# A change to a kernel

A Trainium2 kernel in Tile. Each change is traced through the code before it is run; then its result is given, and at the end why.

## The inputs

From the reference program:

~~~python
D_MODEL = 2048
BATCH = 1
SEQ = 512
DEPTH = 1
CHUNK = 64
N_BRANCH = 3
EPS = 1e-6
HG_DK = 128
HG_DV = 128
HG_WIDTH = D_MODEL // 2
HG_HEADS = HG_WIDTH // HG_DK
HG_VWIDTH = HG_HEADS * HG_DV
S5_WIDTH = D_MODEL // 2
S5_GROUP = 16
S5_GROUPS = S5_WIDTH // S5_GROUP
S5_STATE = 64
FOX_DH = 128
FOX_WIDTH = D_MODEL // 2
FOX_HEADS = FOX_WIDTH // FOX_DH
Q_BLOCK = 128
IN_SIZES = (HG_WIDTH, HG_WIDTH, HG_VWIDTH, HG_VWIDTH,
            S5_WIDTH, S5_WIDTH,
            FOX_WIDTH, FOX_WIDTH, FOX_WIDTH, FOX_HEADS, FOX_WIDTH,
            N_BRANCH * D_MODEL)
IN_WIDTH = sum(IN_SIZES)
kernel_name = 'hybrid_hgrn2_s5_fox_gated_merge'
_drawn_inputs = setup_inputs
def setup_inputs(seed: int = 0) -> dict:
    key = jax.random.key(seed)
    ks = jax.random.split(key, 24)
    f32 = jnp.float32
    nrm = lambda k, shape, s: jax.random.normal(k, shape, f32) * s
    n_idx = jnp.arange(S5_STATE, dtype=f32)
    return {
        'x': nrm(ks[0], (BATCH, SEQ, D_MODEL), 1.0),
        'norm_g': 1.0 + nrm(ks[1], (DEPTH, D_MODEL), 0.02),
        'w_in': nrm(ks[2], (DEPTH, D_MODEL, IN_WIDTH), D_MODEL ** -0.5),
        'b_gate': nrm(ks[3], (DEPTH, N_BRANCH * D_MODEL), 0.02),
        'fox_bf': jax.random.uniform(ks[4], (DEPTH, FOX_HEADS), f32, 1.0, 4.0),
        'hg_lb': nrm(ks[5], (DEPTH, HG_WIDTH), 0.1),
        'hg_norm_g': 1.0 + nrm(ks[6], (DEPTH, HG_VWIDTH), 0.02),
        's5_a_re': -0.5 + nrm(ks[7], (DEPTH, S5_GROUPS, S5_STATE), 0.01),
        's5_a_im': math.pi * n_idx + nrm(ks[8], (DEPTH, S5_GROUPS, S5_STATE), 0.01),
        's5_log_dt': jax.random.uniform(ks[9], (DEPTH, S5_GROUPS), f32, math.log(1e-3), math.log(1e-1)),
        's5_b_re': nrm(ks[10], (DEPTH, S5_GROUPS, S5_STATE, S5_GROUP), (2 * S5_GROUP) ** -0.5),
        's5_b_im': nrm(ks[11], (DEPTH, S5_GROUPS, S5_STATE, S5_GROUP), (2 * S5_GROUP) ** -0.5),
        's5_c_re': nrm(ks[12], (DEPTH, S5_GROUPS, S5_GROUP, S5_STATE), (2 * S5_STATE) ** -0.5),
        's5_c_im': nrm(ks[13], (DEPTH, S5_GROUPS, S5_GROUP, S5_STATE), (2 * S5_STATE) ** -0.5),
        's5_d': nrm(ks[14], (DEPTH, S5_WIDTH), 1.0),
        's5_w_glu': nrm(ks[15], (DEPTH, S5_WIDTH, 2 * S5_WIDTH), S5_WIDTH ** -0.5),
        'w_br_a': nrm(ks[16], (DEPTH, HG_VWIDTH, D_MODEL), HG_VWIDTH ** -0.5),
        'w_br_b': nrm(ks[17], (DEPTH, S5_WIDTH, D_MODEL), S5_WIDTH ** -0.5),
        'w_br_c': nrm(ks[18], (DEPTH, FOX_WIDTH, D_MODEL), FOX_WIDTH ** -0.5),
        'w_out': nrm(ks[19], (DEPTH, D_MODEL, D_MODEL), D_MODEL ** -0.5),
        'final_g': 1.0 + nrm(ks[20], (D_MODEL,), 0.02),
    }
def setup_inputs(seed=0):
    import zlib
    import numpy as np
    out = dict(_drawn_inputs(seed))
    spreads = {}
    factors = {'norm_g': 3.586,
     'b_gate': 8.0,
     'hg_norm_g': 24.294,
     's5_a_re': 64.0,
     's5_a_im': 64.0,
     's5_log_dt': 64.0,
     's5_b_re': 64.0,
     's5_b_im': 64.0,
     's5_c_re': 64.0,
     's5_c_im': 64.0,
     'final_g': 8.252}
    for name, (base, spread) in spreads.items():
        noise = np.random.default_rng([zlib.crc32(name.encode()), seed]).standard_normal(out[name].shape)
        drawn = base * np.exp(spread * noise) if base else spread * noise
        out[name] = __import__('jax').numpy.asarray(drawn.astype(out[name].dtype))
    for name, factor in factors.items():
        out[name] = (out[name] * factor).astype(out[name].dtype)
    return out
~~~

## The kernel

This version passes the check below. Parts that the changes do not touch are left out, as marked.

~~~python
import math
from contextlib import ExitStack
import concourse.bass as bass
import concourse.tile as tile
from concourse import mybir
from concourse._compat import with_exitstack
F32 = mybir.dt.float32
F32R = mybir.dt.float32r
BF16 = mybir.dt.bfloat16
I32 = mybir.dt.int32
U8 = mybir.dt.uint8
AF = mybir.ActivationFunctionType
ALU = mybir.AluOpType
MULT, ADD, SUB, MAX, MIN = ALU.mult, ALU.add, ALU.subtract, ALU.max, ALU.min
P = 128
T = 512
NT = T // P
D = 2048
KD = D // P
W = 1024
KW = W // P
H = 8
EPS = 1e-6
CHUNK = 64
NCH = T // CHUNK
K2, T2 = KD // 2, T // 2
LEVELS = (1, 2, 4, 8, 16, 32, 64)
NPAIR = 32
QP = 4
NQ = NPAIR // QP
L = 4
NC = T // L
AHEAD = 200
NEG = -1.0e30
MAGIC = 12582912.0
# ... lines 36 to 41 left out
PI_CLAMP = 3.1415925
GELU_S = math.sqrt(2.0 / math.pi)
@with_exitstack
def hybrid_kernel(ctx: ExitStack, tc: tile.TileContext, a: dict, out: bass.AP, dbg=None):
    nc = tc.nc
    V, S, G, TE = nc.vector, nc.scalar, nc.gpsimd, nc.tensor
    tt, ts, stt = V.tensor_tensor, V.tensor_scalar, V.scalar_tensor_tensor
    const = ctx.enter_context(tc.tile_pool(name="const", bufs=1))
    wp = ctx.enter_context(tc.tile_pool(name="wp", bufs=2))
    ps = ctx.enter_context(tc.tile_pool(name="ps", bufs=4, space=bass.MemoryType.PSUM))
    sm = ctx.enter_context(tc.tile_pool(name="sm", bufs=4, space=bass.MemoryType.PSUM))
    def acc(name):
        return ps.tile([P, 512], F32, tag="acc", name=name)
    def small(name):
        return sm.tile([P, 512], F32, tag="small", name=name)
    def load_const(key, shape, dt=F32, pool=const):
        t = pool.tile(shape, dt, name=key + "_t")
        nc.gpsimd.dma_start(t, a[key])
        return t
    early = {}
    def split(src, hi, lo):
        S.copy(hi, src)
        tt(lo, src, hi.bitcast(F32), SUB)
    def stream(key, g, k0, nk, n, dst=None):
        if (key, g, k0) in early:
            return early.pop((key, g, k0))
        with tc.high_priority(offset=AHEAD):
            raw = wp.tile([P, nk, n], F32, tag="wraw", name="wraw", bufs=3)
            nc.sync.dma_start(raw, a[key][g][:, k0 * n:(k0 + nk) * n].rearrange("p (k n) -> p k n", k=nk))
            if dst is None:
                hi = wp.tile([P, nk, n], F32R, tag="whi", name="whi", bufs=2)
                lo = wp.tile([P, nk, n], F32R, tag="wlo", name="wlo", bufs=2)
# ... lines 74 to 76 left out
        return hi, lo
    def mm3(o, wh, wl, mh, ml, first, last, swap=False):
        if swap:
            wh, wl, mh, ml = mh, ml, wh, wl
        for i, (l_, r_) in enumerate(((wh, mh), (wh, ml), (wl, mh))):
            TE.matmul(o, l_, r_, start=first and i == 0, stop=last and i == 2)
    def proj_cm(key, g, nk_all, mh, ml, mk=acc, n=256, order=None):
        step = 1024 // n
        outs = [mk(f"{key}{g}_{c}") for c in range(n // P)]
        order = order or range(0, nk_all, step)
        for k0 in order:
            hi, lo = stream(key, g, k0, step, n)
            for c, o in enumerate(outs):
                cs = slice(c * P, (c + 1) * P)
                for k in range(step):
                    mm3(o, hi[:, k, cs], lo[:, k, cs], mh(k0 + k), ml(k0 + k),
                        k0 == order[0] and k == 0, k0 == order[-1] and k == step - 1)
        return outs
    def proj_tm(key, g, nk_all, sh, sl, n, mk=acc, step=4):
        outs = [mk(f"{key}{g}_{t}") for t in range(NT)]
        for k0 in range(0, nk_all, step):
            hi, lo = stream(key, g, k0, step, n)
            for t, o in enumerate(outs):
                for k in range(step):
                    mm3(o[:, :n], hi[:, k, :], lo[:, k, :], sh(k0 + k, t), sl(k0 + k, t),
                        k0 + k == 0, k0 + k == nk_all - 1, swap=True)
        return outs
    def rsqrt(pool, o, x, n):
        r = pool.tile([P, n], F32, tag="rsq_r", name="rsq_r")
        t = pool.tile([P, n], F32, tag="rsq_t", name="rsq_t")
        S.activation(r, x, AF.Ln)
        S.activation(r, r, AF.Exp, scale=-0.5)
        tt(t, r, r, MULT)
        tt(t, t, x, MULT)
        ts(t, t, -0.5, 1.5, MULT, ADD)
        tt(o, r, t, MULT)
    def cmul(o_r, o_i, a_r, a_i, b_r, b_i, t1, t2):
        tt(t1, a_r, b_r, MULT)
        tt(t2, a_i, b_i, MULT)
        tt(o_r, t1, t2, SUB)
        tt(t1, a_r, b_i, MULT)
        tt(t2, a_i, b_r, MULT)
        tt(o_i, t1, t2, ADD)
    def use_ln_exp():
        tc.keep_in_program_order(S.preload_act_table_set("natural_log_exp_and_others"))
    ident = const.tile([P, P], F32, name="ident")
    nc.scalar.dma_start(ident, a["c_ident"])
    ones = const.tile([P, P], F32, name="ones")
    V.memset(ones, 1.0)
    use_ln_exp()
    L_, R_ = "left", "right"
    def pool(name, side):
        cm = tc.tile_pool(name=name, bufs=1, side=side)
        return cm.__enter__(), lambda: cm.__exit__(None, None, None)
    par = const.tile([P, 3, NPAIR], F32, name="par")
    nc.scalar.dma_start(par, a["s5_par"])
    dcol = const.tile([32, NPAIR], F32, name="dcol")
    nc.scalar.dma_start(dcol, a["s5_dskip"])
    bg = const.tile([P, 3, KD], F32, name="bg")
    nc.scalar.dma_start(bg, a["b_gate"])
    hp = ctx.enter_context(tc.tile_pool(name="hp", bufs=1))
    dp = ctx.enter_context(tc.tile_pool(name="dp", bufs=1, space=bass.MemoryType.DRAM))
    hT_hi = hp.tile([P, KD, T], F32R, tag="h0", name="hT_hi")
    hT_lo = hp.tile([P, KD, T], F32R, tag="h1", name="hT_lo")
    tf, end_tf = pool("tf", R_)
    T_hi = [tf.tile([P, K2, T2], F32R, name=f"T_hi{i}") for i in range(4)]
    T_lo = [tf.tile([P, K2, T2], F32R, name=f"T_lo{i}") for i in range(4)]
    xp, end_xp = pool("xp", R_)
    ng = const.tile([P, KD], F32, name="ng")
    xs = [xp.tile([P, D], F32, name=f"x{t}") for t in range(NT)]
    with tc.high_priority():
        for t in range(NT):
            nc.sync.dma_start(xs[t], a["x"][t * P:(t + 1) * P, :])
    nc.scalar.dma_start(ng, a["norm_g"])
    for t in range(NT):
        sq = T_lo[3].rearrange("p k t -> p (k t)")
        ss = xp.tile([P, 1], F32, name="ss", bufs=2)
        rs = xp.tile([P, 1], F32, name="rs", bufs=2)
        S.activation(sq, xs[t], AF.Square, accum_out=ss)
        ts(ss, ss, 1.0 / D, EPS, MULT, ADD)
        rsqrt(xp, rs, ss, 1)
        ts(xs[t], xs[t], rs, None, MULT)
    for k in (0, K2):
        raw = wp.tile([P, 4, 256], F32, tag="wraw", name="wraw", bufs=3)
        tc.keep_in_program_order(nc.sync.dma_start(
            raw, a["w_sg"][0][:, k * 256:(k + 4) * 256].rearrange("p (k n) -> p k n", k=4)))
        hi = wp.tile([P, 4, 256], F32R, tag="whi", name="whi", bufs=2)
        lo = wp.tile([P, 4, 256], F32R, tag="wlo", name="wlo", bufs=2)
        split(raw, hi, lo)
        early["w_sg", 0, k] = hi, lo
    for k0 in range(K2):
        hf = []
        for k in (k0, k0 + K2):
            pt = small("pt")
            for t in range(NT):
                TE.transpose(pt[:, t * P:(t + 1) * P], xs[t][:, k * P:(k + 1) * P], ident)
            hi = S.activation(hT_hi[:, k], pt, AF.Copy, scale=ng[:, k:k + 1])
            lo = stt(hT_lo[:, k], pt, ng[:, k:k + 1], hT_hi[:, k].bitcast(F32), MULT, SUB)
            if k == 0:
                tc.keep_in_program_order(hi)
                tc.keep_in_program_order(lo)
            f = xp.tile([P, T], F32, tag="hf", name="hf", bufs=2)
            S.activation(f, pt, AF.Copy, scale=ng[:, k:k + 1])
            hf.append(f)
        b11, b12, b21, b22 = (f[:, i * T2:(i + 1) * T2] for f in hf for i in range(2))
        t1, t2, t3, t4 = ts_ = [xp.tile([P, T2], F32, name=f"t{i}") for i in range(4)]
        for o, x, y in ((t1, b12, b11), (t3, b22, b12), (t2, b22, t1), (t4, t2, b21)):
            G.tensor_tensor(o, x, y, SUB)
        for i, t_ in enumerate(ts_):
            S.copy(T_hi[i][:, k0], t_)
            tt(T_lo[i][:, k0], t_, T_hi[i][:, k0].bitcast(F32), SUB)
    end_xp()
    ts(bg, bg, 0.5, None, MULT)
    def hh(k):
        return hT_hi[:, k, :]
    def hl(k):
        return hT_lo[:, k, :]
    def hth(k, t):
        return hT_hi[:, k, t * P:(t + 1) * P]
    def htl(k, t):
        return hT_lo[:, k, t * P:(t + 1) * P]
    kept = {}
    sw, end_sw = pool("sw", R_)
    def keep(key, g, t_):
        d = kept[key, g] = dp.tile([P, 2, T], F32, name=f"keep_{key}{g}")
        nc.scalar.dma_start(d.rearrange("p i t -> p (i t)"), t_)
    def fetch(pl, key, g, i=None, tag="kept", bufs=2):
        with tc.high_priority(offset=AHEAD):
            t_ = pl.tile([P, 2, T] if i is None else [P, T], F32, tag=tag, name=tag, bufs=bufs)
            nc.gpsimd.dma_start(t_, kept[key, g] if i is None else kept[key, g][:, i])
        return t_
    def silu2(key, g, z, o=None):
        o = o or sw.tile([P, 2, T], F32, tag="z", name="z", bufs=2)
        for c in range(2):
            th = sw.tile([P, T], F32, name="th")
            S.activation(th, z[c], AF.Tanh, scale=0.5)
            stt(o[:, c], th, 1.0, z[c], ADD, MULT)
        keep(key, g, o.rearrange("p c t -> p (c t)"))
    def gate(n, g, z):
        for c in range(2):
            d = 2 * g + c
            S.activation(z[:, c], z[:, c], AF.Tanh, scale=0.5, bias=bg[:, "abc".index(n), d:d + 1])
        keep("mg" + n, g, z.rearrange("p c t -> p (c t)"))
    count = {"form": 0, "prod": 0}
    def strassen(key, g, n=256, slots=False):
        def bh(j, l):
            ks, tl_ = slice(j * K2, (j + 1) * K2), slice(l * T2, (l + 1) * T2)
            return hT_hi[:, ks, tl_], hT_lo[:, ks, tl_]
        a_ = {}
        gt = G.tensor_tensor
        def raw(i, j):
            if j not in a_:
                a_[j] = t_ = sw.tile([P, K2 * 256], F32, name="raw", bufs=3)
                if n == 256:
                    nc.sync.dma_start(t_, a[key][g][:, j * K2 * 256:(j + 1) * K2 * 256])
                    t_ = t_.rearrange("p (k i n) -> p i k n", i=2, n=P)
                else:
                    t_ = t_.rearrange("p (i k n) -> p i k n", i=2, n=P)
                    for b in range(2):
                        nc.sync.dma_start(t_[:, b], a[key][2 * g + b][:, j * K2 * P:(j + 1) * K2 * P]
                                          .rearrange("p (k n) -> p k n", n=P))
                a_[j] = t_
            return a_[j][:, i]
        def sum_(n, x, y, op, o=None):
            a_[n] = wp.tile([P, K2, P], F32, tag="wraw", name=n, bufs=3) if o is None else o
            gt(a_[n], x, y, op)
        def form(n):
            if n == "s2":
                sum_("s1", raw(1, 0), raw(1, 1), ADD)
                sum_("s2", a_["s1"], raw(0, 0), SUB)
            elif n == "s3":
                sum_("s3", raw(0, 0), raw(1, 0), SUB)
            elif n == "s4":
                sum_("s4", raw(0, 1), a_["s2"], SUB, a_["s2"])
            src = raw(*n) if isinstance(n, tuple) else a_[n]
            pl = sw if count["form"] % 3 == 2 else wp
            count["form"] += 1
            nb = 1 if pl is sw else 2
            hi = pl.tile([P, K2, P], F32R, tag="whi", name="whi", bufs=nb)
            lo = pl.tile([P, K2, P], F32R, tag="wlo", name="wlo", bufs=nb)
            split(src, hi, lo)
            return hi, lo
        def prod(n, b):
            with tc.high_priority(offset=AHEAD):
                hi, lo = form(n)
            count["prod"] += 1
            o = (acc if count["prod"] % 2 else small)("r")[:, :T2]
            for k in range(K2):
                mm3(o, hi[:, k], lo[:, k], b[0][:, k], b[1][:, k], k == 0, k == K2 - 1)
            return o
        def tf_(i):
            return T_hi[i], T_lo[i]
        def half(nm):
            return sw.tile([P, T2], F32, tag=nm, name=nm)
        p1, u2, u3 = half("p1"), half("u2"), half("u3")
        o = sw.tile([P, 2, T], F32, tag="z", name="z", bufs=2)
        def end(i, l, x, y, op):
            if slots:
                d = o[:, i].rearrange("p (t c) -> p c t", t=L)[:, l * (NC // 2):(l + 1) * (NC // 2)]
                x, y = (v.rearrange("p (c t) -> p c t", t=L) for v in (x, y))
            else:
                d = o[:, i, l * T2:(l + 1) * T2]
            tt(d, x, y, op)
        S.copy(p1, prod((0, 0), bh(0, 0)))
        tt(u2, p1, prod("s2", tf_(1)), ADD)
        end(0, 0, p1, prod((0, 1), bh(1, 0)), ADD)
# ... lines 283 to 286 left out
        end(1, 1, u3, r, ADD)
        end(1, 0, u3, prod((1, 1), tf_(3)), SUB)
        end(0, 1, u4, prod("s4", bh(1, 1)), ADD)
        return o
    for g in range(KW // 2):
        if g < 3:
            silu2("sg", g, proj_cm("w_sg", g, KD, hh, hl, order=(0, 8, 4, 12)))
        else:
            z = strassen("w_sg", g)
            silu2("sg", g, [z[:, 0], z[:, 1]], z)
    for n in "cba":
        for g in range(KD // 2):
            gate(n, g, strassen("w_mg" + n, g))
    for key in ("hf", "hq", "hg", "fg", "su"):
        for g in range(KW // 2):
            z = strassen("w_" + key, g, 256 if key == "su" else P, slots=key == "su")
            if key in ("hg", "fg"):
                silu2(key, g, [z[:, 0], z[:, 1]], z)
            else:
                keep(key, g, z.rearrange("p c t -> p (c t)"))
    end_sw()
    end_tf()
    def s5_gen(sp, y_s):
        N = NPAIR
        def tl(nm, shape=None, **kw):
            return sp.tile(shape or [P, N], F32, name=nm, **kw)
        Z = [tl(f"Z{i}", [P, QP, L, 2, 16]) for i in range(2)]
        CA = [tl(f"CA{i}", [P, QP, L + 1, 2, 16]) for i in range(2)]
        TZ = tl("TZ", [P, QP, L, 32])
        EX = [tl(f"EX{i}", [P, QP, NC + 1]) for i in range(2)]
        for z in Z + CA + [TZ] + EX:
            G.memset(z, 0.0)
        ar, ai, ld = par[:, 0, :], par[:, 1, :], par[:, 2, :]
        n_, r_, p_, t_ = tl("n_"), tl("r_"), tl("p_"), tl("t_")
        k_ = sp.tile([P, N], I32, name="k_")
        def exp_exact(o, x):
            ts(r_, x, -300.0, 300.0, MAX, MIN)
            ts(n_, r_, LOG2E, MAGIC, MULT, ADD)
            ts(n_, n_, MAGIC, None, SUB)
            stt(r_, n_, -LN2_HI, r_, MULT, ADD)
            stt(r_, n_, -LN2_LO, r_, MULT, ADD)
            ts(p_, r_, 1.0 / 5040, None, MULT)
            for c in (720, 120, 24, 6, 2, 1):
                stt(p_, p_, 1.0 / c, r_, ADD, MULT)
            ts(p_, p_, 1.0, None, ADD)
            for i in range(2):
                ts(t_, n_, -126.0, 127.0, MAX, MIN)
                tt(n_, n_, t_, SUB)
                ts(k_, t_, 127.0, 8388608.0, ADD, MULT)
                tt(o if i else p_, p_, k_.bitcast(F32), MULT)
        dt_, mag, ang = tl("dt_"), tl("mag"), tl("ang")
        exp_exact(dt_, ld)
# ... lines 339 to 356 left out
        t1, t2 = tl("t1"), tl("t2")
# ... lines 358 to 377 left out
        NU = 7
        u_r, u_i = tl("u_r", [P, NU, N]), tl("u_i", [P, NU, N])
        w_r, w_i, v_r, v_i = tl("w_r"), tl("w_i"), tl("v_r"), tl("v_i")
        def unit(o_r, o_i, x_r, x_i):
            tt(t1, x_r, x_r, MULT)
            tt(t2, x_i, x_i, MULT)
            tt(t1, t1, t2, ADD)
            ts(t1, t1, -0.5, 1.5, MULT, ADD)
            tt(o_r, x_r, t1, MULT)
            tt(o_i, x_i, t1, MULT)
# ... lines 388 to 395 left out
        def su(q):
            U = tl("U", [P, QP, NC], bufs=2)
            z = kept["su", q // 2][:, q % 2].rearrange("(j r) (t c) -> t r j c", j=QP, t=L)
            for t in range(L):
                nc.gpsimd.dma_start(U[32 * (L - 1 - t):32 * (L - t)], z[t])
            return U
        def out_(q, ga):
            pt = small("s5yt")
            for t in range(L):
                TE.transpose(pt[:, t * P:(t + 1) * P], ga[:, t * P:(t + 1) * P], ident)
            S.activation(y_s[:, q].rearrange("p (c t) -> p t c", t=L),
                         pt.rearrange("p (t c) -> p t c", t=L), AF.Copy, scale=0.5)
        TA, TB = tl("TA", [P, QP, NC]), tl("TB", [P, QP, NC])
        def tables(q):
# ... lines 410 to 438 left out
            PH = [tl(f"PH{i}", [P, QP, NC]) for i in range(2)]
# ... lines 440 to 453 left out
        def matrices(q):
            js = slice(q * QP, (q + 1) * QP)
            VIN = [tl(f"VIN{i}", [P, QP, P]) for i in range(2)]
# ... lines 457 to 477 left out
        for q in range(NQ + 1):
# ... lines 479 to 485 left out
            VIN = matrices(q)
# ... lines 487 to 493 left out
            WV = [tl(f"WV{i}", [P, QP, NC]) for i in range(2)]
# ... lines 495 to 520 left out
    def fox_gen(fp, c_s):
        tri = load_const("c_tri", [P, P], pool=fp)
        cmask = load_const("c_cmask", [P, P], pool=fp)
        cmask_bf = fp.tile([P, P], BF16, name="cmask_bf")
        ident_bf = fp.tile([P, P], BF16, name="ident_bf")
        V.tensor_copy(cmask_bf, cmask)
        V.tensor_copy(ident_bf, ident)
        bf = fp.tile([P, H], F32, name="bf")
        nc.gpsimd.dma_start(bf, a["fox_bf"].partition_broadcast(P))
        scale = float(P) ** -0.5
        def values(p):
            v_ps = proj_tm("w_fv", p, KD, hth, htl, 258)
            v_s = fp.tile([P, NT, 256], F32, name="v_s", bufs=2)
            fx = fp.tile([P, NT, 2], F32, name="fx")
# ... lines 535 to 537 left out
            ls, z, z2, pl = (fp.tile([P, NT, 2], F32, name=n, bufs=2) for n in ("ls", "lz", "lz2", "lp"))
# ... lines 539 to 550 left out
            lsp = fp.tile([P, NT, 2], F32, name="lsp", bufs=2)
# ... lines 552 to 556 left out
        def queries(h):
            q_ps, = proj_cm("w_fq", h, KD, hh, hl, n=P)
            q_s = fp.tile([P, T], F32, name="q_s", bufs=2)
            S.activation(q_s, q_ps, AF.Copy, scale=scale)
            return q_s
        def keys(h):
            k_ps, = proj_cm("w_fk", h, KD, hh, hl, n=P)
            k_s = fp.tile([P, T], F32, name="k_s", bufs=2)
            S.copy(k_s, k_ps)
            return k_s
# ... lines 567 to 572 left out
        for h in range(H):
# ... lines 574 to 576 left out
            if i == 0:
# ... lines 578 to 581 left out
                ct = fp.tile([P, NT, 2], F32, name="ct")
                V.tensor_copy(ct, pc[:, 0:8].rearrange("p (t h) -> p t h", h=2))
            dg = fp.tile([P, NT, P], F32, name="dg")
# ... lines 585 to 587 left out
            pr = [fp.tile([P, (t + 1) * P], F32, name=f"pr{t}") for t in range(NT)]
            mx = fp.tile([P, NT], F32, name="mx")
            sums = fp.tile([P, NT], F32, name="sums")
# ... lines 591 to 613 left out
            PT = [fp.tile([P, T - j * P], F32, name=f"PT{j}") for j in range(NT)]
# ... lines 615 to 628 left out
    def hgrn_gen(gp, a_s):
        reset = load_const("c_reset", [P, T], pool=gp)
        lm = gp.tile([P, len(LEVELS), P], U8, name="lm")
        for n0 in (0, 4):
            n = min(4, len(LEVELS) - n0)
            lmf = gp.tile([P, T], F32, tag="X", name="lmf", bufs=3)
# ... lines 635 to 638 left out
        lb, tmp, a_lb, l1m, dlm = (gp.tile([P, H], F32, name=n) for n in ("lb", "lbt", "a_lb", "l1m", "dlm"))
# ... lines 640 to 649 left out
        S.activation(l1m, lb, AF.Ln, scale=-1.0, bias=1.0)
        tt(dlm, l1m, a_lb, SUB)
        def t5(nm, **kw):
            return gp.tile([P, T], F32, tag=nm, name=nm, **kw)
        def decays(h):
# ... lines 655 to 668 left out
            F = t5("F", bufs=2)
            V.tensor_tensor_scan(F, reset, ls, 0.0, MULT, ADD)
            return k, F
        ts(hng, hng, 0.5, None, MULT)
        def queries(h):
            return fetch(gp, "hq", h // 2, h % 2, tag="q")
        def gates(h):
            return fetch(gp, "hg", h // 2, h % 2, tag="gs")
        nxt = decays(0), queries(0), gates(0)
        for h in range(H):
# ... lines 679 to 682 left out
            more = h + 1 < H
            if more:
                kF = decays(h + 1)
            ST = gp.tile([P, NT, P], F32, name="ST", bufs=2)
            pd = small("hpd")
            for t in range(NT):
                sl = slice(t * P, (t + 1) * P)
                TE.matmul(pd[:, sl], k[:, sl], q[:, sl], start=True, stop=True)
            tt(ST, pd.rearrange("p (t s) -> p t s", t=NT),
               ident.unsqueeze(1).to_broadcast([P, NT, P]), MULT)
            def level(n, X):
                pl = small("hpl")
                for t in range(NT):
                    sl = slice(t * P, (t + 1) * P)
                    TE.matmul(pl[:, sl], X[:, sl], X[:, sl], start=True, stop=True)
                V.copy_predicated(ST, lm[:, n, :].unsqueeze(1).to_broadcast([P, NT, P]),
                                  pl.rearrange("p (t s) -> p t s", t=NT))
            for n, b in enumerate(LEVELS[:-1]):
                nb = T // (2 * b)
                X, E = t5("X", bufs=3), t5("E", bufs=2)
                v = lambda t_: t_.rearrange("p (n h b) -> p n h b", h=2, b=b)
                Fv, Xv, Ev = v(F), v(X), v(E)
                mid = Fv[:, :, 0, b - 1:b].to_broadcast([P, nb, b])
                tt(Ev[:, :, 0], mid, Fv[:, :, 0], SUB)
                tt(Ev[:, :, 1], Fv[:, :, 1], mid, SUB)
                S.activation(E, E, AF.Exp)
                tt(Xv[:, :, 0], Ev[:, :, 0], v(k)[:, :, 0], MULT)
                tt(Xv[:, :, 1], Ev[:, :, 1], v(q)[:, :, 1], MULT)
                level(n, X)
                if n == 2 and more:
                    q_ = queries(h + 1)
            if more:
                g_ = gates(h + 1)
            yield
            c3 = lambda t_: t_.rearrange("p (c s) -> p c s", s=CHUNK)
            F3 = c3(F)
            eL = gp.tile([P, NCH, 1], F32, name="eL")
            S.activation(eL, F3[:, :, CHUNK - 1:], AF.Exp)
            Kd, Qd, X = t5("X", bufs=3), t5("X", bufs=3), t5("E", bufs=2)
            tt(c3(Kd), F3[:, :, CHUNK - 1:].to_broadcast([P, NCH, CHUNK]), F3, SUB)
            S.activation(Kd, Kd, AF.Exp)
            S.activation(Qd, F, AF.Exp)
            tt(Kd, Kd, k, MULT)
            tt(Qd, Qd, q, MULT)
            v = lambda t_: t_.rearrange("p (n h s) -> p n h s", h=2, s=CHUNK)
            V.tensor_copy(v(X)[:, :, 0], v(Kd)[:, :, 0])
            V.tensor_copy(v(X)[:, :, 1], v(Qd)[:, :, 1])
# ... lines 730 to 733 left out
            for c, o in ((3, 2), (7, 6)):
                ts(Q3[:, c], Q3[:, c], eL[:, o], None, MULT)
            po = small("hpo")
            for j in (0, 2):
                TE.matmul(po[:, j * P:(j + 1) * P], Kd[:, j * P:(j + 1) * P],
                          Qd[:, (j + 1) * P:(j + 2) * P], start=True, stop=True)
            S1 = gp.tile([P, 2, P], F32, name="S1")
            S.copy(S1, po.rearrange("p (n h s) -> p n h s", h=2, s=P)[:, :, 0])
            ee = gp.tile([P, 2, 1], F32, name="ee")
            tt(ee[:, 0], eL[:, 2], eL[:, 3], MULT)
            tt(ee[:, 1], eL[:, 4], eL[:, 5], MULT)
            KQ = t5("X", bufs=3)
# ... lines 746 to 751 left out
            ts(Q2[:, P:], Qd[:, 384:512], ee[:, 1], None, MULT)
            p2 = small("hp2")
            for j in range(2):
                TE.matmul(p2[:, j * 256:(j + 1) * 256], K2[:, j * P:(j + 1) * P], Q2, start=True, stop=True)
            S2 = gp.tile([P, 2, 2, P], F32, name="S2")
            S.copy(S2, p2.rearrange("p (j i s) -> p j i s", j=2, i=2))
            def blk(s_, t):
                if t == s_:
                    return ST[:, t]
                if t == s_ + 1 and s_ != 1:
                    return S1[:, s_ // 2]
                return S2[:, s_, t - 2]
            pout = small("hpout")
            for t in range(NT):
                for s_ in range(t + 1):
                    TE.matmul(pout[:, t * P:(t + 1) * P], blk(s_, t), v_s[:, s_, i * P:(i + 1) * P],
                              start=s_ == 0, stop=s_ == t)
            if more:
                nxt = kF, q_, g_
            sq, o_s = t5("E", bufs=2), t5("E", bufs=2)
            ss = gp.tile([P, NT], F32, name="oss")
            rs = gp.tile([P, NT], F32, name="ors")
            for t in range(NT):
                sl = slice(t * P, (t + 1) * P)
                S.activation(sq[:, sl], pout[:, sl], AF.Square, accum_out=ss[:, t:t + 1])
            ts(ss, ss, 1.0 / P, EPS, MULT, ADD)
            rsqrt(gp, rs, ss, NT)
            tt(o_s.rearrange("p (t s) -> p t s", t=NT), pout.rearrange("p (t s) -> p t s", t=NT),
               rs.unsqueeze(2).to_broadcast([P, NT, P]), MULT)
            pt = small("hpt")
            for t in range(NT):
                sl = slice(t * P, (t + 1) * P)
                TE.transpose(pt[:, sl], o_s[:, sl], ident)
            stt(a_s[:, h], pt, hng[:, hc], gs, MULT, MULT)
            yield
    cy, end_cy = pool("cy", L_)
    c_s = cy.tile([P, KW, T], F32, tag="s0", name="c_s")
    y_s = cy.tile([P, KW, T], F32, tag="s1", name="y_s")
    def hgrn_values(p):
        v_ps = proj_tm("w_hi", p, KD, hth, htl, 256)
        v_s = wp.tile([P, NT, 256], F32, tag="wraw", name="hv", bufs=3)
        for t in range(NT):
            S.copy(v_s[:, t], v_ps[t][:, 0:256])
        keep("hi", p, v_s.rearrange("p t n -> p (t n)"))
    fp, end_fp = pool("fox", L_)
    sp, end_sp = pool("s5", R_)
    s5, fox = s5_gen(sp, y_s), fox_gen(fp, c_s)
    for o in "fsfsf" + "fsffsffsfs" * H:
        next(s5 if o == "s" else fox, None)
    for g in (fox, s5):
        for _ in g:
            pass
    end_sp()
    end_fp()
    def split_branch(o, src):
        for k in range(KW):
            split(src[:, k], o[:, 0, k], o[:, 1, k])
        return lambda k: o[:, 0, k], lambda k: o[:, 1, k]
    def branch():
        return hp.tile([P, 2, KW, T], F32R, tag="h0", name="branch")
    def merge(pl, key, bh, bl, first=False):
        for g in range(KD // 2):
            th = fetch(pl, "mg" + key, g)
            b_ps = proj_cm("w_br" + key, g, KW, bh, bl)
            for c in range(2):
                d = 2 * g + c
                stt(th[:, c], th[:, c], 1.0, b_ps[c], ADD, MULT)
                if first:
                    S.activation(mer[:, d], th[:, c], AF.Copy, scale=0.5)
                else:
                    stt(mer[:, d], th[:, c], 0.5, mer[:, d], MULT, ADD)
            yield
    def glu_and_merges(pl):
        yield from merge(pl, "c", *split_branch(branch(), c_s), first=True)
        yh, yl = split_branch(branch(), y_s)
        b_s = cy.tile([P, KW, T], F32, tag="s1", name="b_s")
        for g in range(KW // 2):
            p2 = fetch(pl, "sg", g)
            z1 = proj_cm("w_glu1", g, KW, yh, yl)
            yield
            z2 = proj_cm("w_glu2", g, KW, yh, yl)
            for c in range(2):
                th = pl.tile([P, T], F32, tag="th", name="th", bufs=2)
                S.activation(th, z2[c], AF.Tanh, scale=0.5)
                stt(th, th, 1.0, z1[c], ADD, MULT)
                stt(b_s[:, 2 * g + c], th, 0.25, p2[:, c], MULT, MULT)
            yield
        yield from merge(pl, "b", *split_branch(branch(), b_s))
    mer = hp.tile([P, KD, T], F32, tag="h1", name="mer")
    kp, end_kp = pool("kp", R_)
    gp, end_gp = pool("hg", R_)
    rest = glu_and_merges(kp)
    next(rest)
    a_s = cy.tile([P, KW, T], F32, tag="s0", name="a_s")
    hgrn = hgrn_gen(gp, a_s)
    for o in "grgrr" * H:
        next(hgrn if o == "g" else rest, None)
    end_gp()
    for _ in rest:
        pass
    end_kp()
    lp, end_lp = pool("lp", R_)
    m_lo = lp.tile([P, KD, T], F32R, name="m_lo")
    br, end_br = pool("br", R_)
    for _ in merge(br, "a", *split_branch(br.tile([P, 2, KW, T], F32R, name="branch_a"), a_s)):
        pass
    end_br()
    m_hi = hp.tile([P, KD, T], F32R, tag="h0", name="m_hi")
    for k in range(KD):
        split(mer[:, k], m_hi[:, k], m_lo[:, k])
    end_cy()
    op, end_op = pool("op", R_)
    fg = op.tile([P, D], F32, name="fg")
    nc.gpsimd.dma_start(fg, a["final_g"].partition_broadcast(P))
    xo = [op.tile([P, D], F32, name=f"xo{t}") for t in range(NT)]
    for t in range(NT):
        nc.gpsimd.dma_start(xo[t], a["x"][t * P:(t + 1) * P, :])
    use_ln_exp()
    mh = lambda k, t: m_hi[:, k, t * P:(t + 1) * P]
    ml = lambda k, t: m_lo[:, k, t * P:(t + 1) * P]
    NG = D // 512
    ss = [op.tile([P, NG], F32, name=f"ss{t}") for t in range(NT)]
    def finish(t, g, o_ps):
        sl = slice(g * 512, (g + 1) * 512)
        sq = op.tile([P, 512], F32, name="sq", bufs=2)
        tt(xo[t][:, sl], o_ps, xo[t][:, sl], ADD)
        S.activation(sq, xo[t][:, sl], AF.Square, accum_out=ss[t][:, g:g + 1])
    for g in range(NG - 1):
        o_ps = proj_tm("w_out", g, KD, mh, ml, 512, step=2, mk=acc if g % 2 else small)
        for t in range(NT):
            finish(t, g, o_ps[t])
    wl, end_wl = pool("wl", L_)
    wl_hi = hp.tile([P, KD, 512], F32R, tag="h1", name="wl_hi")
    wl_lo = wl.tile([P, KD, 512], F32R, name="wl_lo")
    for k in range(0, KD, 2):
        stream("w_out", NG - 1, k, 2, 512, dst=(wl_hi[:, k:k + 2], wl_lo[:, k:k + 2]))
    for t in range(NT):
        o_ps = acc(f"o_last{t}")
        for k in range(KD):
            mm3(o_ps, wl_hi[:, k], wl_lo[:, k], mh(k, t), ml(k, t), k == 0, k == KD - 1, swap=True)
        finish(t, NG - 1, o_ps)
        s1 = op.tile([P, 1], F32, name="s1", bufs=2)
        rs = op.tile([P, 1], F32, name="rs", bufs=2)
        tt(ss[t][:, 0:2], ss[t][:, 0:2], ss[t][:, 2:4], ADD)
        tt(s1, ss[t][:, 0:1], ss[t][:, 1:2], ADD)
        ts(s1, s1, 1.0 / D, EPS, MULT, ADD)
        rsqrt(op, rs, s1, 1)
        for i in range(2):
            sl = slice(i * (D // 2), (i + 1) * (D // 2))
            stt(xo[t][:, sl], xo[t][:, sl], rs, fg[:, sl], MULT, MULT)
            (nc.scalar if i else nc.sync).dma_start(out[t * P:(t + 1) * P, sl], xo[t][:, sl])
    end_wl()
    end_op()
    end_lp()
_COLS = {}
_off = 0
for _n, _w in (("hq", 1024), ("hf", 1024), ("hi", 1024), ("hg", 1024), ("su", 1024), ("sg", 1024),
               ("fq", 1024), ("fk", 1024), ("fv", 1024), ("ff", 8), ("fg", 1024),
               ("mga", 2048), ("mgb", 2048), ("mgc", 2048)):
    _COLS[_n] = (_off, _w)
    _off += _w
def _layout(inp):
    import numpy as np
    def f(n):
        return np.asarray(inp[n])
    def blocks(w, n):
        k, m = w.shape
        return np.ascontiguousarray(w.reshape(k // P, P, m // n, n).transpose(2, 1, 0, 3).reshape(m // n, P, -1))
    w_in = f("w_in")[0]
    def cols(n):
        o, w = _COLS[n]
        return w_in[:, o:o + w]
    r = {}
    r["x"] = f("x")[0]
    r["norm_g"] = f("norm_g")[0].reshape(KD, P).T
    r["final_g"] = f("final_g")
    r["fox_bf"] = f("fox_bf")[0]
    r["b_gate"] = f("b_gate")[0].reshape(3, KD, P).transpose(2, 0, 1)
    r["hg_lb"] = f("hg_lb")[0].reshape(H, P).T
    r["hg_norm_g"] = f("hg_norm_g")[0].reshape(H, P).T
# ... lines 932 to 944 left out
    def gp(v):
        return v.reshape(NPAIR, 2, 64).transpose(1, 2, 0).reshape(P, NPAIR)
# ... lines 947 to 961 left out
def kernel(**inputs):
# ... lines 963 to 967 left out
    args = {k[3:]: nc.dram_tensor(k, v.shape, mybir.dt.from_np(v.dtype), kind="ExternalInput").ap()
            for k, v in arrays.items()}
    out = nc.dram_tensor("out_0", (T, D), F32, kind="ExternalOutput").ap()
# ... lines 971 to 975 left out
~~~

## The check

Each version is built for the chip and then run in the instruction-level simulator with its race detector on. The run must end, and the outputs must be finite and agree with the reference within bounds. A version can fail by a data race, a semaphore race, a deadlock, NaN or inf, wrong values, a read of memory that it has not written, or a refusal by the build. The simulator fills memory that was never written with NaN and refuses most reads of bytes that still belong to an earlier tile. Tile gives a tile its slot at its first write; tiles of one tag take their slots in the order in which the code first writes them, while other ready work may be reordered; a deadlock over slots is found when the kernel is built.

## Change 1, to the kernel above

~~~diff
--- before.py
+++ after.py
@@ -133,7 +133,6 @@
     dcol = const.tile([32, NPAIR], F32, name="dcol")
     nc.scalar.dma_start(dcol, a["s5_dskip"])
     bg = const.tile([P, 3, KD], F32, name="bg")
-    nc.scalar.dma_start(bg, a["b_gate"])
     hp = ctx.enter_context(tc.tile_pool(name="hp", bufs=1))
     dp = ctx.enter_context(tc.tile_pool(name="dp", bufs=1, space=bass.MemoryType.DRAM))
     hT_hi = hp.tile([P, KD, T], F32R, tag="h0", name="hT_hi")
@@ -143,50 +142,55 @@
     T_lo = [tf.tile([P, K2, T2], F32R, name=f"T_lo{i}") for i in range(4)]
     xp, end_xp = pool("xp", R_)
     ng = const.tile([P, KD], F32, name="ng")
-    xs = [xp.tile([P, D], F32, name=f"x{t}") for t in range(NT)]
+    xs = xp.tile([P, NT, D], F32, name="xs")
     with tc.high_priority():
         for t in range(NT):
-            nc.sync.dma_start(xs[t], a["x"][t * P:(t + 1) * P, :])
+            nc.sync.dma_start(xs[:, t], a["x"][t * P:(t + 1) * P, :])
     nc.scalar.dma_start(ng, a["norm_g"])
     for t in range(NT):
-        sq = T_lo[3].rearrange("p k t -> p (k t)")
-        ss = xp.tile([P, 1], F32, name="ss", bufs=2)
-        rs = xp.tile([P, 1], F32, name="rs", bufs=2)
-        S.activation(sq, xs[t], AF.Square, accum_out=ss)
+        sq = T_lo[t].rearrange("p k t -> p (k t)")
+        ss = xp.tile([P, 1], F32, name="ss", bufs=NT)
+        rs = xp.tile([P, 1], F32, name="rs", bufs=NT)
+        S.activation(sq, xs[:, t], AF.Square, accum_out=ss)
         ts(ss, ss, 1.0 / D, EPS, MULT, ADD)
         rsqrt(xp, rs, ss, 1)
-        ts(xs[t], xs[t], rs, None, MULT)
+        for q in range(4):
+            sl = slice(q * 512, (q + 1) * 512)
+            last = ts(xs[:, t, sl], xs[:, t, sl], rs, None, MULT)
+    tc.keep_in_program_order(last)
     for k in (0, K2):
         raw = wp.tile([P, 4, 256], F32, tag="wraw", name="wraw", bufs=3)
         tc.keep_in_program_order(nc.sync.dma_start(
             raw, a["w_sg"][0][:, k * 256:(k + 4) * 256].rearrange("p (k n) -> p k n", k=4)))
         hi = wp.tile([P, 4, 256], F32R, tag="whi", name="whi", bufs=2)
         lo = wp.tile([P, 4, 256], F32R, tag="wlo", name="wlo", bufs=2)
-        split(raw, hi, lo)
+        tc.keep_in_program_order(S.copy(hi, raw))
+        tc.keep_in_program_order(tt(lo, raw, hi.bitcast(F32), SUB))
         early["w_sg", 0, k] = hi, lo
-    for k0 in range(K2):
-        hf = []
-        for k in (k0, k0 + K2):
-            pt = small("pt")
-            for t in range(NT):
-                TE.transpose(pt[:, t * P:(t + 1) * P], xs[t][:, k * P:(k + 1) * P], ident)
-            hi = S.activation(hT_hi[:, k], pt, AF.Copy, scale=ng[:, k:k + 1])
-            lo = stt(hT_lo[:, k], pt, ng[:, k:k + 1], hT_hi[:, k].bitcast(F32), MULT, SUB)
-            if k == 0:
-                tc.keep_in_program_order(hi)
-                tc.keep_in_program_order(lo)
-            f = xp.tile([P, T], F32, tag="hf", name="hf", bufs=2)
-            S.activation(f, pt, AF.Copy, scale=ng[:, k:k + 1])
-            hf.append(f)
-        b11, b12, b21, b22 = (f[:, i * T2:(i + 1) * T2] for f in hf for i in range(2))
-        t1, t2, t3, t4 = ts_ = [xp.tile([P, T2], F32, name=f"t{i}") for i in range(4)]
-        for o, x, y in ((t1, b12, b11), (t3, b22, b12), (t2, b22, t1), (t4, t2, b21)):
-            G.tensor_tensor(o, x, y, SUB)
-        for i, t_ in enumerate(ts_):
-            S.copy(T_hi[i][:, k0], t_)
-            tt(T_lo[i][:, k0], t_, T_hi[i][:, k0].bitcast(F32), SUB)
-    end_xp()
-    ts(bg, bg, 0.5, None, MULT)
+    def b_half(k, l):
+        return xs[:, 2 * l:2 * l + 2, k * P:(k + 1) * P]
+    for k in [k0 + d for k0 in (0, 4) for d in (*range(4), *range(K2, K2 + 4))]:
+        pt = small("pt")
+        for t in range(NT):
+            TE.transpose(pt[:, t * P:(t + 1) * P], xs[:, t, k * P:(k + 1) * P], ident)
+        hi = S.activation(hT_hi[:, k], pt, AF.Copy, scale=ng[:, k:k + 1])
+        lo = stt(hT_lo[:, k], pt, ng[:, k:k + 1], hT_hi[:, k].bitcast(F32), MULT, SUB)
+        if k == 0:
+            tc.keep_in_program_order(hi)
+            tc.keep_in_program_order(lo)
+        S.activation(xs[:, :, k * P:(k + 1) * P], pt.rearrange("p (t n) -> p t n", t=NT), AF.Copy,
+                     scale=ng[:, k:k + 1])
+    def h_sums():
+        tp = lambda v: v.rearrange("p (l n) -> p l n", l=2)
+        for k in range(K2):
+            b11, b12, b21, b22 = (b_half(k + K2 * j, l) for j in range(2) for l in range(2))
+            t1, t2, t3, t4 = ts_ = [xp.tile([P, T2], F32, name=f"t{i}") for i in range(4)]
+            for o, x, y in ((t1, b12, b11), (t3, b22, b12), (t2, b22, tp(t1)), (t4, tp(t2), b21)):
+                G.tensor_tensor(tp(o), x, y, SUB)
+            for i, t_ in enumerate(ts_):
+                S.copy(T_hi[i][:, k], t_)
+                tt(T_lo[i][:, k], t_, T_hi[i][:, k].bitcast(F32), SUB)
+    nc.scalar.dma_start(bg, a["b_gate"])
     def hh(k):
         return hT_hi[:, k, :]
     def hl(k):
@@ -196,7 +200,6 @@
     def htl(k, t):
         return hT_lo[:, k, t * P:(t + 1) * P]
     kept = {}
-    sw, end_sw = pool("sw", R_)
     def keep(key, g, t_):
         d = kept[key, g] = dp.tile([P, 2, T], F32, name=f"keep_{key}{g}")
         nc.scalar.dma_start(d.rearrange("p i t -> p (i t)"), t_)
@@ -205,10 +208,9 @@
             t_ = pl.tile([P, 2, T] if i is None else [P, T], F32, tag=tag, name=tag, bufs=bufs)
             nc.gpsimd.dma_start(t_, kept[key, g] if i is None else kept[key, g][:, i])
         return t_
-    def silu2(key, g, z, o=None):
-        o = o or sw.tile([P, 2, T], F32, tag="z", name="z", bufs=2)
+    def silu2(key, g, z, o):
         for c in range(2):
-            th = sw.tile([P, T], F32, name="th")
+            th = gw.tile([P, T], F32, name="th")
             S.activation(th, z[c], AF.Tanh, scale=0.5)
             stt(o[:, c], th, 1.0, z[c], ADD, MULT)
         keep(key, g, o.rearrange("p c t -> p (c t)"))
@@ -217,6 +219,15 @@
             d = 2 * g + c
             S.activation(z[:, c], z[:, c], AF.Tanh, scale=0.5, bias=bg[:, "abc".index(n), d:d + 1])
         keep("mg" + n, g, z.rearrange("p c t -> p (c t)"))
+    gw, end_gw = pool("gw", L_)
+    for g in range(3):
+        z = gw.tile([P, 2, T], F32, tag="z", name="z", bufs=2)
+        silu2("sg", g, proj_cm("w_sg", g, KD, hh, hl, order=(0, 8, 4, 12)), z)
+        if g == 0:
+            h_sums()
+    end_xp()
+    ts(bg, bg, 0.5, None, MULT)
+    sw, end_sw = pool("sw", R_)
     count = {"form": 0, "prod": 0}
     def strassen(key, g, n=256, slots=False):
         def bh(j, l):
@@ -269,7 +280,7 @@
         def half(nm):
             return sw.tile([P, T2], F32, tag=nm, name=nm)
         p1, u2, u3 = half("p1"), half("u2"), half("u3")
-        o = sw.tile([P, 2, T], F32, tag="z", name="z", bufs=2)
+        o = gw.tile([P, 2, T], F32, tag="z", name="z", bufs=2)
         def end(i, l, x, y, op):
             if slots:
                 d = o[:, i].rearrange("p (t c) -> p c t", t=L)[:, l * (NC // 2):(l + 1) * (NC // 2)]
@@ -288,12 +299,8 @@
         end(1, 0, u3, prod((1, 1), tf_(3)), SUB)
         end(0, 1, u4, prod("s4", bh(1, 1)), ADD)
         return o
-    for g in range(KW // 2):
-        if g < 3:
-            silu2("sg", g, proj_cm("w_sg", g, KD, hh, hl, order=(0, 8, 4, 12)))
-        else:
-            z = strassen("w_sg", g)
-            silu2("sg", g, [z[:, 0], z[:, 1]], z)
+    z = strassen("w_sg", 3)
+    silu2("sg", 3, [z[:, 0], z[:, 1]], z)
     for n in "cba":
         for g in range(KD // 2):
             gate(n, g, strassen("w_mg" + n, g))
@@ -306,6 +313,7 @@
                 keep(key, g, z.rearrange("p c t -> p (c t)"))
     end_sw()
     end_tf()
+    end_gw()
     def s5_gen(sp, y_s):
         N = NPAIR
         def tl(nm, shape=None, **kw):
@@ -709,8 +717,10 @@
                 tt(Xv[:, :, 0], Ev[:, :, 0], v(k)[:, :, 0], MULT)
                 tt(Xv[:, :, 1], Ev[:, :, 1], v(q)[:, :, 1], MULT)
                 level(n, X)
-                if n == 2 and more:
-                    q_ = queries(h + 1)
+                if n == 2:
+                    if more:
+                        q_ = queries(h + 1)
+                    yield
             if more:
                 g_ = gates(h + 1)
             yield
@@ -778,12 +788,12 @@
             rsqrt(gp, rs, ss, NT)
             tt(o_s.rearrange("p (t s) -> p t s", t=NT), pout.rearrange("p (t s) -> p t s", t=NT),
                rs.unsqueeze(2).to_broadcast([P, NT, P]), MULT)
+            yield
             pt = small("hpt")
             for t in range(NT):
                 sl = slice(t * P, (t + 1) * P)
                 TE.transpose(pt[:, sl], o_s[:, sl], ident)
             stt(a_s[:, h], pt, hng[:, hc], gs, MULT, MULT)
-            yield
     cy, end_cy = pool("cy", L_)
     c_s = cy.tile([P, KW, T], F32, tag="s0", name="c_s")
     y_s = cy.tile([P, KW, T], F32, tag="s1", name="y_s")
@@ -796,13 +806,11 @@
     fp, end_fp = pool("fox", L_)
     sp, end_sp = pool("s5", R_)
     s5, fox = s5_gen(sp, y_s), fox_gen(fp, c_s)
-    for o in "fsfsf" + "fsffsffsfs" * H:
+    for o in "fssfssfs" + "fsffsffsfs" * (H - 1):
         next(s5 if o == "s" else fox, None)
-    for g in (fox, s5):
-        for _ in g:
-            pass
+    for _ in s5:
+        pass
     end_sp()
-    end_fp()
     def split_branch(o, src):
         for k in range(KW):
             split(src[:, k], o[:, 0, k], o[:, 1, k])
@@ -815,14 +823,11 @@
             b_ps = proj_cm("w_br" + key, g, KW, bh, bl)
             for c in range(2):
                 d = 2 * g + c
-                stt(th[:, c], th[:, c], 1.0, b_ps[c], ADD, MULT)
-                if first:
-                    S.activation(mer[:, d], th[:, c], AF.Copy, scale=0.5)
-                else:
-                    stt(mer[:, d], th[:, c], 0.5, mer[:, d], MULT, ADD)
+                stt(mer[:, d] if first else th[:, c], th[:, c], 1.0, b_ps[c], ADD, MULT)
+                if not first:
+                    tt(mer[:, d], th[:, c], mer[:, d], ADD)
             yield
     def glu_and_merges(pl):
-        yield from merge(pl, "c", *split_branch(branch(), c_s), first=True)
         yh, yl = split_branch(branch(), y_s)
         b_s = cy.tile([P, KW, T], F32, tag="s1", name="b_s")
         for g in range(KW // 2):
@@ -836,30 +841,37 @@
                 stt(th, th, 1.0, z1[c], ADD, MULT)
                 stt(b_s[:, 2 * g + c], th, 0.25, p2[:, c], MULT, MULT)
             yield
+        yield from merge(pl, "c", *split_branch(branch(), c_s), first=True)
         yield from merge(pl, "b", *split_branch(branch(), b_s))
     mer = hp.tile([P, KD, T], F32, tag="h1", name="mer")
+    ap, end_ap = pool("ap", R_)
+    a_s = ap.tile([P, KW, T], F32, name="a_s")
     kp, end_kp = pool("kp", R_)
+    rest = glu_and_merges(kp)
+    for o in "rfrfrf":
+        next(fox if o == "f" else rest)
+    end_fp()
     gp, end_gp = pool("hg", R_)
-    rest = glu_and_merges(kp)
-    next(rest)
-    a_s = cy.tile([P, KW, T], F32, tag="s0", name="a_s")
     hgrn = hgrn_gen(gp, a_s)
-    for o in "grgrr" * H:
+    for o in "grgrgr" * H:
         next(hgrn if o == "g" else rest, None)
+    for _ in hgrn:
+        pass
     end_gp()
     for _ in rest:
         pass
     end_kp()
-    lp, end_lp = pool("lp", R_)
+    end_cy()
+    lp, end_lp = pool("lp", L_)
     m_lo = lp.tile([P, KD, T], F32R, name="m_lo")
     br, end_br = pool("br", R_)
     for _ in merge(br, "a", *split_branch(br.tile([P, 2, KW, T], F32R, name="branch_a"), a_s)):
         pass
     end_br()
+    end_ap()
     m_hi = hp.tile([P, KD, T], F32R, tag="h0", name="m_hi")
     for k in range(KD):
         split(mer[:, k], m_hi[:, k], m_lo[:, k])
-    end_cy()
     op, end_op = pool("op", R_)
     fg = op.tile([P, D], F32, name="fg")
     nc.gpsimd.dma_start(fg, a["final_g"].partition_broadcast(P))
@@ -874,8 +886,9 @@
     def finish(t, g, o_ps):
         sl = slice(g * 512, (g + 1) * 512)
         sq = op.tile([P, 512], F32, name="sq", bufs=2)
-        tt(xo[t][:, sl], o_ps, xo[t][:, sl], ADD)
+        stt(xo[t][:, sl], o_ps, 0.5, xo[t][:, sl], MULT, ADD)
         S.activation(sq, xo[t][:, sl], AF.Square, accum_out=ss[t][:, g:g + 1])
+        tt(xo[t][:, sl], xo[t][:, sl], fg[:, sl], MULT)
     for g in range(NG - 1):
         o_ps = proj_tm("w_out", g, KD, mh, ml, 512, step=2, mk=acc if g % 2 else small)
         for t in range(NT):
@@ -896,10 +909,13 @@
         tt(s1, ss[t][:, 0:1], ss[t][:, 1:2], ADD)
         ts(s1, s1, 1.0 / D, EPS, MULT, ADD)
         rsqrt(op, rs, s1, 1)
-        for i in range(2):
-            sl = slice(i * (D // 2), (i + 1) * (D // 2))
-            stt(xo[t][:, sl], xo[t][:, sl], rs, fg[:, sl], MULT, MULT)
-            (nc.scalar if i else nc.sync).dma_start(out[t * P:(t + 1) * P, sl], xo[t][:, sl])
+        for i in range(4):
+            sl = slice(i * 512, (i + 1) * 512)
+            if i % 2:
+                S.activation(xo[t][:, sl], xo[t][:, sl], AF.Copy, scale=rs)
+            else:
+                ts(xo[t][:, sl], xo[t][:, sl], rs, None, MULT)
+            (nc.scalar if i % 2 else nc.sync).dma_start(out[t * P:(t + 1) * P, sl], xo[t][:, sl])
     end_wl()
     end_op()
     end_lp()
~~~

### Trace

1. Hunks in order.
   - The `bg` DMA moves below the norm.
   - `xs` becomes one `[P, NT, D]` tile. `sq` uses `T_lo[t]`, and `ss`/`rs` get 4 slots.
   - The scaling is cut in quarters, and more instructions are pinned.
   - The transpose loop writes the scaled result back into `xs`. `hf` goes away and `h_sums` reads `xs`.
   - New left pool `gw` holds `z` and `th`. The first three `w_sg` groups run before `end_xp()`.
   - hgrn gets a third yield, and its last yield moves before `pt`.
   - Schedules of s5, fox, rest and hgrn change. fox overlaps glu, and merge c follows glu.
   - `a_s` moves to pool `ap`. `lp` goes left, and `end_cy` comes earlier.
   - The 0.5 moves from `merge` to `finish`, and `fg` is applied there. The output is cut in four.

2. Norm. For t=0, `sq = T_lo[0]` is 8·256 = 2048 elements, equal to D. t=3 uses `T_lo[3]` as before. The true `T_lo` values are written later, by `tt(T_lo[i][:, k], ...)` to the same tile, so write-after-write is tracked. `rs` multiplies quarters 0..3, which cover columns 0..2047. All of `xs` is written by four DMAs first.

3. Does the write-back destroy input that is still needed? For k=0, four transposes read `xs[:, t, 0:128]`, then the activation writes exactly those columns from `pt`. k=8 reads 1024:1152 and k=15 reads 1920:2048, each untouched until its own turn. The write depends on `pt`, hence on the transposes. The list gives 0-3, 8-11, 4-7, 12-15, so all 16 appear. Output and `pt.rearrange` are both [128,4,128]. ScalarE may read PSUM and write SBUF.

4. Operands of `h_sums`. `b_half(k, l)` is `xs[:, 2l:2l+2, kP:(k+1)P]`, that is time l·256..l·256+255 in transposed form, as `f[:, i*T2:]` was. The generator runs j outer and l inner, giving b11, b12, b21, b22 as before. GpSimd gets [P,2,128] views of SBUF only. t2 reads t1 on the same partitions, so each Q7 core reads what it wrote itself, and the dependency is tracked. k=7 reads columns 7 and 15, both written.

5. Early tiles. `early` holds keys 0 and 8, and order (0, 8, 4, 12) pops both before `stream` asks for k0=4. The two `whi`/`wlo` slots are freed by the matmuls of 0 and 8. The pins follow code order: `last` depends only on x, the copies on raw, and `hi`/`lo` of k=0 on `pt`. No pin points backwards.

6. Does `gw` beside `xp` fit?
   - const: 512+512+384+128+192+64 = 1792.
   - wp: 7 slots at 4·258·4 = 4128, giving 28896.
   - hp: 65536. tf: 65536.
   - xp: 32768 + 4·1024 + 10 small slots at 32 = 37184.
   - gw: 8192+2048 = 10240.
   - Total 209184, against 208 KiB = 212992, the approximate usable size in the Trainium skill's page "SBUF — State Buffer".
   - The later `sw` phase has 24576 raw, 8192 for `whi`/`wlo`, at least 3072 in halves, and z/th, about 208 KB, unchanged by the move.
   
   The sum leaves 3808 bytes.

7. `bg` is loaded after the transposes, halved after `end_xp`, and first read by `gate` later. `silu2` reads no `bg`. `gw` and `sw` are looked up when called, and both exist by then.

8. Pool stacks. Right: tf, xp; xp ends; sw; sw and tf end. Left: gw ends before cy opens. Later left: cy, fox, with `end_fp` on top. Right: ap, kp, hg; hg and kp end; br opens and ends; ap ends; op. Left: cy ends, lp, wl. Every exit is at the top of its side.

9. fox counts. The old schedule gave 3+48 = 51 f turns plus a drain. The new one gives 3 + 7·6 = 45, then 3 in "rfrfrf" with no default, in total 48, with no drain. Would `next` raise StopIteration, or leave `c_s[:, 7]` unwritten? The yields are in the left-out part of `fox_gen`. Three prelude turns, six per head, and three for a last head without next projections would give exactly 48, but the printed lines do not settle it.

10. `branch()` takes tag h0, the slot of `hT_hi`, at the first r. A projection by fox after that would be a slot cycle. Only the last three fox turns follow it. Head 7 has no next head to project, yet the calls to `values` and `hgrn_values` are left out. Accumulators: z1 holds two of four `acc` across a yield, leaving two for fox. This stays an open risk.

11. s5 gets 5+28 = 33 turns and is then drained, so `y_s` is complete before `split_branch(branch(), y_s)`. `b_s` takes s1 after those splits. `c_s` keeps s0 until merge c, and `a_s` has its own pool. rest has 8+8+8 = 24 yields. It is advanced 3 and up to 24 more with a default, then drained.

12. hgrn: three yields per head, 24 turns, then a drain that runs the final `pt` and `stt` of head 7. `gs`, `hc` and `o_s` stay local to the head, and the next head's `E` tiles are written after those reads in code. `po`, `pout` and the others are consumed before each yield.

13. Space of the hg phase: 96224 + cy 32768 + ap 16384 + kp 12288 = 157664, leaving 55328. The printed gp tiles come to about 33 KB. `decays` and the v fetch are partly hidden, so the total cannot be formed. For "rfrfrf", ap and kp take 28672, while the printed s5 tiles they replace exceed 35 KB, so that phase shrinks.

14. Arithmetic. `mer` becomes the sum without 0.5: c writes it with `first=True`, then b and a add. `finish` applies 0.5 to `o_ps`, which is linear in `mer`, so the value is equal. Square reads `xo` before the multiply by `fg`, and that overwrite is ordered by the tracked read. The final scale by `rs` follows. `fg` is loaded before the loop. Slices 0..3 cover 2048, and each DMA reads what it follows.

15. Weighing. Every printed access closes. The riskiest new access is the in-place write of `xs[:, :, k*P:(k+1)*P]`, closed by the transposes into `pt` that it reads. What remains is the fox turn count with h0 reuse, and the hg space, both behind hidden lines. The numbers 45+3 fit a deliberate count. The forecast is a pass.

Verdict before the run: it passes the check (chance of passing: 77 in 100).

### Result

The version passed the check.

## Why change 1 passed

A near version read memory that it had not written, or went out of bounds:

~~~text
RuntimeError: Attempt to read data for sbuf tensor a_s_16317 (id: 1688) accessed memory that's potentially conflicting with
  - WV1_16266 (line 320, id: 1685)
~~~

From that version to this one:

~~~diff
--- before.py
+++ after.py
@@ -795,5 +795,4 @@
                 TE.transpose(pt[:, sl], o_s[:, sl], ident)
             stt(a_s[:, h], pt, hng[:, hc], gs, MULT, MULT)
-            yield
     cy, end_cy = pool("cy", L_)
     c_s = cy.tile([P, KW, T], F32, tag="s0", name="c_s")
@@ -857,4 +856,6 @@
     for o in "grgrgr" * H:
         next(hgrn if o == "g" else rest, None)
+    for _ in hgrn:
+        pass
     end_gp()
     for _ in rest:
~~~

The easiest place to break is the turn count of `hgrn`. Per head the printed code yields at `if n == 2:`, before `c3`, and before `pt = small("hpt")`, so 24 yields over 8 heads. `"grgrgr" * H` gives 24 g turns, and the last one stops at head 7's third yield, before its `stt(a_s[:, h], pt, hng[:, hc], gs, MULT, MULT)`. The added `for _ in hgrn:` / `pass` runs that rest before `split_branch(..., a_s)` reads all eight heads.

The near version also yielded after the `stt` and had no drain. With four yields per head, 24 turns finish heads 0 to 5 only. `a_s[:, 6]` and `a_s[:, 7]` were never written, yet merge a reads them. Pool `ap` opens on the right after `end_sp()`, so those bytes can still belong to an s5 tile. The message names exactly that: a read of `a_s` conflicting with `WV1`.

The rule comes from the message and the code: most reads of bytes that still belong to an earlier tile are refused, and a generator's statements run only if it is advanced past them. Dropping the yield without the drain would still leave `a_s[:, 7]` unwritten (not run).

On a chip. No chip run of this version is shown, and a pass in the simulator leaves that open.

The trace in hindsight. The forecast was right. Step 12 decided it: three yields per head, 24 turns, then the drain that runs head 7's `pt` and `stt`. Recounted, 3·8 = 24 agrees. Step 15 ranks the in-place `xs` write as the riskiest access, while the near version broke at the `hgrn` count. Steps 9, 10 and 13 rested on left-out lines: the yields of `fox_gen`, its late projections against the reuse of h0, and the hg space. The pass settles these for the build and simulator: 48 fox turns suffice for `c_s`, no slot cycle arises, and the pools fit. Step 6's 209184 bytes, 3808 below 212992, recounts correctly.

To carry over. When a change adds or moves yields in an interleaved generator, count yields against turns and check that a drain or a further turn runs any code after the last yield before its output is read.
